# A change to a kernel

A Trainium2 kernel in raw Bass. Each change is traced through the code before it is run; then its result is given, and at the end why.

## The inputs

From the reference program:

~~~python
D_MODEL = 1024
BATCH = 1
SEQ = 256
DEPTH = 1
N_MEM = 256
ATTN_HEADS = 8
HEAD_DIM = 64
D_ATTN = ATTN_HEADS * HEAD_DIM
D_CONV = D_MODEL - D_ATTN
CONV_WIDTH = 31
Q_BLOCK = 128
MEM_HEADS = 4
MEM_HEAD_DIM = D_MODEL // MEM_HEADS
N_GROUPS = 4
EXPERTS_PER_GROUP = 8
N_EXPERTS = N_GROUPS * EXPERTS_PER_GROUP
TOP_K_IN_GROUP = 2
D_EXPERT = D_MODEL // 2
EPS = 1e-6
OFF_Q = 0
OFF_K = OFF_Q + D_ATTN
OFF_V = OFF_K + D_ATTN
OFF_F = OFF_V + D_ATTN
OFF_C = OFF_F + ATTN_HEADS
D_IN = OFF_C + 2 * D_CONV
HG_HEADS = 8
HG_DK = 128
HG_DV = 128
HG_WIDTH = HG_HEADS * HG_DK
HG_VWIDTH = HG_HEADS * HG_DV
HG_CHUNK = 64
NSA_HEADS = 16
NSA_KV = 4
NSA_GROUP = NSA_HEADS // NSA_KV
NSA_DH = 64
NSA_WIDTH = NSA_HEADS * NSA_DH
NSA_KVW = NSA_KV * NSA_DH
CMP_LEN = 32
CMP_STRIDE = 16
CMP_HIDDEN = 256
SEL_BLOCK = 64
SEL_TOPK = 16
WINDOW = 512
Q_BLOCK_2 = 64
ROPE_THETA = 500000.0
ROPE_DIM = NSA_DH // 4
D_FF = 4 * D_MODEL
PLE_DIM = 256
NEG = -1e30
N_IN = int(sum(IN_SIZES))
def setup_inputs(seed=0):
    out = dict(first_inputs(seed))
    for name, value in second_inputs(seed + 1).items():
        if name != "x":
            out[name + "_2"] = value
    return out
def setup_inputs(seed=0):
    import zlib
    import numpy as np
    out = dict(_drawn_inputs(seed))
    spreads = {}
    factors = {'b_dw': 2.804,
     'conv_ln_b': 3.82,
     'norm_mem_g': 4.055,
     'mem_norm_g': 4.771,
     'b_route_group': 21.56,
     'b_route_expert': 36.922,
     'cmp_pe_k_2': 8.0,
     'b_glu': 2.862,
     'norm_ffn_g': 8.0}
    for name, (base, spread) in spreads.items():
        noise = np.random.default_rng([zlib.crc32(name.encode()), seed]).standard_normal(out[name].shape)
        drawn = base * np.exp(spread * noise) if base else spread * noise
        out[name] = jnp.asarray(drawn.astype(out[name].dtype))
    for name, factor in factors.items():
        out[name] = (out[name] * factor).astype(out[name].dtype)
    return out
~~~

## The kernel

This version passes the check below. Parts that the changes do not touch are left out, as marked.

~~~python
from contextlib import ExitStack
import numpy as np
# ... lines 3 to 8 stand in the diff
ACT = mybir.ActivationFunctionType
AX = mybir.AxisListType
P = 128
T, D = 256, 1024
TT, KT = T // P, D // P
EPS = 1e-6
BIG = 1e30
HEADS, HEAD_DIM = 8, 64
# ... lines 17 to 32 left out
ROPE_DIM, ROPE_THETA = 16, 500000.0
# ... lines 34 to 36 left out
PAGE = 2048
# ... lines 38 to 44 left out
def shape_constants():
    cols, parts = {}, []
    def put(name, a):
        a = np.asarray(a, np.float32).reshape(P, -1)
        start = sum(x.shape[1] for x in parts)
        cols[name] = (start, start + a.shape[1])
        parts.append(a)
# ... lines 52 to 61 left out
    half = ROPE_DIM // 2
    inv = (ROPE_THETA ** (-np.arange(half) * 2.0 / ROPE_DIM)).astype(np.float32)
# ... lines 64 to 66 left out
    put("sin", to_half(np.sin(angle)))
    end = np.arange(N_CMP) * CMP_STRIDE + CMP_LEN - 1
    seen = to_half((end[None, :] <= np.arange(T)[:, None]).astype(np.float32))
    put("cmp_seen", seen)
    put("cmp_bias", (seen - 1.0) * np.float32(BIG))
    return np.concatenate(parts, 1), cols
def two_blocks_kernel(nc, d, const_cols, out):
    ctx = ExitStack()
# ... lines 75 to 80 stand in the diff
        cols = sb("cols", [P, 256])
        small = sb("small", [P, 512])
        route_w = sb("route_w", [P, KT, 36])
        route_b = sb("route_b", [P, 36])
        forget_w = sb("forget_w", [P, KT, HEADS])
        forget_b = sb("forget_b", [HEADS, 1])
        pos = sb("pos", [P, TT, EXPERTS])
        gate = sb("gate", [P, TT, EXPERTS])
        busiest = sb("busiest", [P, 1], I32)
        ps = ctx.enter_context(nc.psum_tensor("ps", [P, BANKS, 512], F32))
        sems = {}
        def sem(name):
            if name not in sems:
                sems[name] = ctx.enter_context(nc.semaphore(name))
            return sems[name]
        for b in range(BANKS):
            sem(f"bank_filled{b}"), sem(f"bank_drained{b}")
        def page(i, start=0, size=PAGE):
            if i < 12:
# ... lines 100 to 105 stand in the diff
            a, b = const_cols[name]
            return consts[:, a:b]
        ident = const("ident")
        param_col, at = {}, 0
        for name, n in PARAM_ROWS:
            param_col[name] = at
            at += n
        n_rows = at
# ... lines 114 to 120 left out
        xT = grid(page(2), KT)
# ... lines 122 to 157 left out
        nkv = ring[:, 3 * SLOT + 2 * PAGE:3 * SLOT + 2 * PAGE + TT * 1536].rearrange("p (t n) -> p t n", t=TT)
# ... lines 159 to 169 left out
        cmp_wv2 = CMP[:, 1280:1408].rearrange("p (c n) -> p c n", c=2)
        cmp_hid = CMP[:, 1408:1664]
        cmp_hidT = CMP[:, 1664:1920].rearrange("p (c n) -> p c n", c=2)
        cmp_kT = CMP[:, 1920:1980]
        cmp_v = page(13, 1024, 1024).rearrange("p (g n) -> p g n", g=NSA_KV)
        ffT = [grid(page(3 + n), KT) for n in range(4)]
        mlp_out = grid(page(7), TT)
        p_tok = grid(page(8, 0, 512), TT)
# ... lines 178 to 183 stand in the diff
        units, unit_at = [], {}
        def unit(name, src, k, n, n_slots):
            slot = len(units) % n_slots if n_slots == 6 else (len(units) - first_late) % 3
            unit_at[name] = (len(units), slot, k, n)
            units.append((name, src, slot, k, n))
        off_c = 3 * D_ATTN + HEADS
        for name, start in (("conv_g", off_c + D_CONV), ("conv_a", off_c), ("q", 0), ("k", D_ATTN), ("v", 2 * D_ATTN)):
            unit(name, rows(d["w_in"][0], KT)[:, :, start:start + 512], KT, 512, 6)
# ... lines 192 to 208 left out
        for key, w in (("branch_b", "w_branch_b_2"), ("out2_", "w_out_2")):
            for c in range(2):
                unit(f"{key}{c}", rows(d[w][0], KT)[:, :, c * 512:c * 512 + 512], KT, 512, 3)
        for c in range(8):
            unit(f"up{c}", rows(d["w_up_2"][0], KT)[:, :, c * 512:c * 512 + 512], KT, 512, 3)
        for c in range(2):
            for k in range(4):
                unit(f"down{c}{k}", rows(d["w_down_2"][0][k * D:k * D + D], KT)[:, :, c * 512:c * 512 + 512], KT, 512, 3)
# ... lines 217 to 222 stand in the diff
                before_experts = list(loads)
                loads = [v + 16 * PAIRS for v in loads]
            loads[slot] += 16
            landed_value[name] = loads[slot]
        def slot_view(slot, k, n):
            return ring[:, slot * SLOT:slot * SLOT + k * n].rearrange("p (k n) -> p k n", k=k)
        expert_w = [slot_view(expert_slot[n], *((KT, 512) if n < 4 else (4, 1024))) for n in range(6)]
        fills, unit_last_fill = {}, {}
        def filled_by(eng, name):
            n = fills[name]
            eng.wait_ge(sem(f"bank_filled{n % BANKS}"), n // BANKS + 1)
            return ps[:, n % BANKS, :]
        def drained_by(eng, *names):
            for name in names:
                n = fills[name]
                eng.wait_ge(sem(f"bank_drained{n % BANKS}"), n // BANKS + 1)
# ... lines 239 to 245 left out
        for branch, (kT, v0) in enumerate(((ksT, 768), (kwT, 1280))):
            for t in range(TT):
                for half in range(2):
                    n = len(blocks2)
                    blocks2.append(dict(
                        name=f"nsa{branch}{t}{half}", t=t, nk=P * (t + 1), n=2 + n, scale=1.0, branch=branch, half=half,
                        p=page((6, 7, 10)[n % 3], 0, HEADS * P * (t + 1)).rearrange("p (h k) -> p h k", h=HEADS),
                        pt=page((8, 12)[n % 2], 0, HEADS * P * (t + 1)).rearrange("p (n q) -> p n q", q=P),
                        q=lambda h, t=t, half=half: nq_rotT[64 * (h % 2):64 * (h % 2) + 64, 4 * half + h // 2, t * P:t * P + P],
# ... lines 255 to 260 stand in the diff
            return [stat(64 + 24 * blk["n"] + 8 * j, 8) for j in range(3)]
        with nc.Block() as block:
            @block.tensor
            def _(pe):
                def open_bank(name):
                    n = fills[name] = len(fills)
                    if n >= BANKS:
                        pe.wait_ge(sem(f"bank_drained{n % BANKS}"), n // BANKS)
                    return ps[:, n % BANKS, :]
                def close_bank(ins, name):
                    ins.then_inc(sem(f"bank_filled{fills[name] % BANKS}"), 1)
                def use(name):
                    _, slot, k, n = unit_at[name]
                    pe.wait_ge(sem(f"weights_landed{slot}"), landed_value[name])
                    return slot_view(slot, k, n)
                def feature_major(name, tag, rhs):
                    w = use(name)
                    for c in range(2):
                        bank = open_bank(f"{tag}{c}")
                        for half in range(2):
                            at = (2 * c + half) * P
                            for k in range(KT):
                                mm = nc.tensor.matmul(bank[:, half * T:half * T + T], w[:, k, at:at + P], rhs[:, k, :],
                                                      start=k == 0, stop=k == KT - 1)
                        close_bank(mm, f"{tag}{c}")
                    unit_last_fill[name] = f"{tag}1"
                def token_major(name, tag, lhs):
                    w = use(name)
                    for t in range(TT):
                        bank = open_bank(f"{tag}{t}")
# ... lines 291 to 293 left out
                        close_bank(mm, f"{tag}{t}")
                    unit_last_fill[name] = f"{tag}1"
                def transposes(tag, src):
                    for j in range(4):
                        bank = open_bank(f"{tag}{j}")
                        for k in (2 * j, 2 * j + 1):
                            for t in range(TT):
                                at = (k % 2) * T + t * P
                                mm = nc.tensor.transpose(bank[:, at:at + P], src[:, t, k * P:k * P + P], ident)
                        close_bank(mm, f"{tag}{j}")
                def turn_half(tag, src, t):
                    for f in range(2):
                        bank = open_bank(f"{tag}{t}{f}")
# ... lines 307 to 309 left out
                        close_bank(mm, f"{tag}{t}{f}")
                def half_turned(tag, t):
                    drained_by(pe, f"{tag}{t}0", f"{tag}{t}1")
                def token_pair(names, lhs, before_part):
                    w = [use(name) for name in names]
                    for t in range(TT):
                        for c, name in enumerate(names):
                            if (t, c) in before_part:
                                before_part[t, c]()
                            bank = open_bank(f"{name}{t}")
                            for k in range(KT):
                                mm = nc.tensor.matmul(bank, lhs[:, k, t * P:t * P + P], w[c][:, k, :], start=k == 0, stop=k == KT - 1)
                            close_bank(mm, f"{name}{t}")
                    for name in names:
                        unit_last_fill[name] = f"{name}1"
                def feature_pair(names, rhs, turn_second, second_turned):
                    w = [use(names[0])]
                    banks = {}
                    for t in range(TT):
                        for u, name in enumerate(names):
                            if t == 0 and u == 1:
                                turn_second()
                                w.append(use(name))
                            if t == 1 and u == 0:
                                second_turned()
                            for c in range(2):
                                if t == 0:
                                    banks[u, c] = open_bank(f"{name}{c}")
                                for half in range(2):
                                    at, to = (2 * c + half) * P, half * T + t * P
                                    for k in range(KT):
                                        mm = nc.tensor.matmul(banks[u, c][:, to:to + P], w[u][:, k, at:at + P], rhs[:, k, t * P:t * P + P],
                                                              start=k == 0, stop=k == KT - 1)
                                if t == 1:
                                    close_bank(mm, f"{name}{c}")
                    for name in names:
                        unit_last_fill[name] = f"{name}1"
# ... lines 347 to 349 left out
                def scores(blk):
                    nk = blk["nk"]
                    per = 512 // nk
                    for f in range(HEADS // per):
                        name = f"{blk['name']}S{f}"
                        bank = open_bank(name)
# ... lines 356 to 362 left out
                        close_bank(mm, name)
                def turn_probs(blk):
                    pe.wait_ge(sem("probs_ready"), blk["n"] + 1)
                    tiles = HEADS * blk["nk"] // P
                    flat = blk["p"].rearrange("p h (j k) -> p (h j) k", k=P)
                    for f in range(tiles // 4):
                        name = f"{blk['name']}T{f}"
                        bank = open_bank(name)
                        for j in range(4):
                            mm = nc.tensor.transpose(bank[:, j * P:j * P + P], flat[:, 4 * f + j, :], ident)
                        close_bank(mm, name)
                def weigh_values(blk):
                    nj = blk["nk"] // P
                    drained_by(pe, *[f"{blk['name']}T{f}" for f in range(HEADS * nj // 4)])
                    bank = open_bank(f"{blk['name']}O")
                    for n, h in enumerate(HEAD_OF):
# ... lines 379 to 381 left out
                    close_bank(mm, f"{blk['name']}O")
                pe.wait_ge(sem("consts_landed"), 16)
                pe.wait_ge(sem("params_landed"), 16 * (len(PARAM_ROWS) + 1))
                bank = open_bank("params")
                nc.tensor.transpose(bank[:, 0:n_rows], page(8, 0, P)[0:n_rows, :], ident[0:n_rows, 0:n_rows])
                close_bank(nc.tensor.transpose(bank[:, P:P + 4 * TAPS], page(8, P, P)[0:4 * TAPS, :],
# ... lines 388 to 390 left out
                feature_pair(["conv_g", "conv_a"], xT, lambda: normed_half("mixT", 1, 2), lambda: half_turned("mixT", 1))
                feature_major("q", "q", xT)
                feature_major("k", "k", xT)
                pe.wait_ge(sem("forget_landed"), 32)
                bank = open_bank("forget")
                for k in range(KT):
                    mm = nc.tensor.matmul(bank[0:HEADS, 0:T], forget_w[:, k, :], xT[:, k, :], start=k == 0, stop=k == KT - 1)
                close_bank(mm, "forget")
                token_major("v", "v", xT)
                pe.wait_ge(sem("mem_normed"), 2)
                transposes("memT", mem_normed)
                drained_by(pe, *[f"memT{j}" for j in range(4)])
                for c in range(2):
                    feature_major(f"mem_kv{c}", f"mem_k{c}", memT)
                pe.wait_ge(sem("key_bias_ready"), 1)
                drained_by(pe, "q0", "q1", "k0", "k1", "v0", "v1")
# ... lines 407 to 430 left out
                drained_by(pe, "attn1T0", "attn1T1")
# ... lines 432 to 435 left out
                drained_by(pe, "mem_q00", "mem_q01", "mem_q10", "mem_q11")
# ... lines 437 to 453 left out
                drained_by(pe, "crossT00", "crossT01", "crossT10", "crossT11")
# ... lines 455 to 461 left out
                drained_by(pe, *[f"crossO{f}" for f in range(4)])
# ... lines 463 to 484 left out
                def experts(tag, n_pairs, landed_sems, landed_base):
                    s = lambda name: sem(f"{tag}_{name}")
# ... lines 487 to 496 left out
                    def product(n, first, tiles, name):
                        for e in range(2):
                            slot = expert_slot[first + e]
                            pe.wait_ge(landed_sems[slot], landed_base[slot] + (n + 1) * 16)
# ... lines 501 to 540 left out
                landed = [sem(f"weights_landed{b}") for b in range(6)]
# ... lines 542 to 553 left out
                for c in range(2):
                    token_major(f"hg{c}", f"hg{c}", xT)
                def level(n):
                    pe.wait_ge(sem("level_ready"), n + 1)
                    if n and LEVELS[n - 1] == P:
                        src = grid(hx[n % 2], HG_HEADS)
                        for f in range(2):
                            bank = open_bank(f"level{n}_{f}")
# ... lines 562 to 564 left out
                            close_bank(mm, f"level{n}_{f}")
                        return
                    left, right = (grid(hk, HG_HEADS), grid(hq, HG_HEADS)) if n == 0 else [grid(hx[n % 2], HG_HEADS)] * 2
                    for f in range(4):
                        bank = open_bank(f"level{n}_{f}")
# ... lines 570 to 573 left out
                        close_bank(mm, f"level{n}_{f}")
                late = ["nq0", "nq1", "kv0", "kv1", "kv2", "ga0", "ga1", "gb0", "gb1"]
                for n in range(len(LEVELS) + 1):
                    token_major(late[n], late[n], xT)
                    if n == 2:
                        pe.wait_ge(sem("gates_landed"), 16)
                        bank = open_bank("sel_gates")
                        for t in range(TT):
                            for k in range(KT):
                                mm = nc.tensor.matmul(bank[:, t * 48:t * 48 + 48], xT[:, k, t * P:t * P + P], w_gates[:, k, :],
                                                      start=k == 0, stop=k == KT - 1)
                        close_bank(mm, "sel_gates")
                    level(n)
                def both_halves(key, start):
                    for f in range(2):
                        bank = open_bank(f"{key}T{f}")
# ... lines 590 to 595 left out
                        close_bank(mm, f"{key}T{f}")
                drained_by(pe, *[f"{u}{t}" for u in ("nq0", "nq1", "kv0") for t in range(TT)])
# ... lines 598 to 604 left out
                drained_by(pe, *[f"level{len(LEVELS)}_{f}" for f in range(2)])
                drained_by(pe, *[f"hi{c}{t}" for c in range(2) for t in range(TT)])
                diag = scores_diag.rearrange("p (h t q) -> p h t q", h=HG_HEADS, t=TT)
                cross = grid(scores_cross, HG_HEADS)
                for t in range(TT):
                    for f in range(2):
                        bank = open_bank(f"rec{t}{f}")
# ... lines 612 to 617 left out
                        close_bank(mm, f"rec{t}{f}")
                drained_by(pe, "kcT0", "kcT1", "vcT0", "vcT1")
                w = [use("cmp_k"), use("cmp_v")]
                bank = open_bank("cmp_hid")
# ... lines 622 to 625 left out
                close_bank(mm, "cmp_hid")
                unit_last_fill["cmp_k"] = unit_last_fill["cmp_v"] = "cmp_hid"
                drained_by(pe, *[f"nq_rotT{j}" for j in range(4)], "ksT0", "ksT1", "kwT0", "kwT1")
                scores(blocks2[0])
                scores(blocks2[1])
                drained_by(pe, "cmp_hid")
                bank = open_bank("cmp_hidT")
                for c in range(2):
                    mm = nc.tensor.transpose(bank[:, c * P:c * P + P], cmp_hid[:, c * P:c * P + P], ident)
                close_bank(mm, "cmp_hidT")
                drained_by(pe, "cmp_hidT")
                pe.wait_ge(sem("cmp_w2_landed"), 48)
                bank = open_bank("cmp_kT")
# ... lines 639 to 641 left out
                close_bank(mm, "cmp_kT")
                bank = open_bank("cmp_v")
# ... lines 644 to 647 left out
                close_bank(mm, "cmp_v")
                pe.wait_ge(sem("y_a_ready"), 1)
                transposes("y_aT", normed)
                drained_by(pe, "cmp_kT", *[f"nqT{j}" for j in range(4)])
                for t in range(TT):
                    for odd in range(2):
                        bank = open_bank(f"cmpS{t}{odd}")
# ... lines 655 to 658 left out
                        close_bank(mm, f"cmpS{t}{odd}")
                drained_by(pe, *[f"y_aT{j}" for j in range(4)])
                token_major("branch_a0", "branch_a0", y_aT)
                for t in range(TT):
                    pe.wait_ge(sem("cmp_probs_ready"), t + 1)
                    bank = open_bank(f"cmpT{t}")
# ... lines 665 to 667 left out
                    close_bank(mm, f"cmpT{t}")
                scores(blocks2[2])
                turn_probs(blocks2[0])
                drained_by(pe, "cmpT0", "cmpT1")
                pe.wait_ge(sem("cmp_v_ready"), 1)
                for t in range(TT):
                    for f in range(2):
                        bank = open_bank(f"cmpO{t}{f}")
# ... lines 676 to 678 left out
                        close_bank(mm, f"cmpO{t}{f}")
# ... lines 680 to 694 left out
                    turn_half("mergedT", mix_a, t)
                def merged_first():
                    merged(0)
                half_turned("y_bT", 0)
                token_pair(["branch_b0", "branch_b1"], y_bT,
                           {(0, 1): y_b_second, (1, 0): lambda: half_turned("y_bT", 1), (1, 1): merged_first})
                half_turned("mergedT", 0)
                token_pair(["out2_0", "out2_1"], xT, {(0, 1): lambda: merged(1), (1, 0): lambda: half_turned("mergedT", 1),
# ... lines 703 to 710 stand in the diff
                    for t in range(TT):
                        mm = nc.tensor.transpose(bank[:, k * T + t * P:k * T + t * P + P], p_tok[:, t, k * P:k * P + P], ident)
                close_bank(mm, "pT")
# ... lines 714 to 728 stand in the diff
                drained_by(pe, "pT")
                w = use("ple")
                for c in range(2):
                    for t in range(TT):
                        bank = open_bank(f"ple{c}{t}")
                        for k in range(2):
                            mm = nc.tensor.matmul(bank, pT[:, k, t * P:t * P + P], w[:, k, c * 512:c * 512 + 512], start=k == 0, stop=k == 1)
                        close_bank(mm, f"ple{c}{t}")
                unit_last_fill["ple"] = "ple11"
# ... lines 738 to 742 left out
                token_pair(["ple_gate0", "ple_gate1"], xT, {(0, 1): lambda: x_half(1), (1, 0): lambda: half_turned("pleT", 1)})
# ... lines 744 to 755 left out
            def _(dve):
                V = nc.vector
                def step(ins, name="dve_step", wait=True):
                    counted(dve, ins, name, wait)
                def drain(ins, fill, wait=False):
                    drains(dve, ins, fill, wait)
# ... lines 762 to 802 left out
                def softmax(blk):
# ... lines 804 to 810 left out
                    top, _, _ = block_stats(blk)
# ... lines 812 to 822 left out
                def inverse_sums(blk):
                    dve.wait_ge(sem("probs_ready"), blk["n"] + 1)
                    _, sums, inv = block_stats(blk)
# ... lines 826 to 832 left out
                for t in range(TT):
                    half_turned("mixT", xT, t, "norm_mix_g")
                step(V.memset(z[:, :, 0:TAPS - 1], 0.0))
                for f in range(2):
                    drained_by(dve, f"conv_g{f}")
                    bank = filled_by(dve, f"conv_a{f}")
                    for cb in (2 * f, 2 * f + 1):
                        ins = V.scalar_tensor_tensor(out=z[:, cb, TAPS - 1:ZW], in0=bank[:, (cb % 2) * T:(cb % 2) * T + T],
# ... lines 841 to 844 left out
                def convolve(taps):
                    for w in taps:
                        for cb in range(DVE_CONV):
                            dve.wait_ge(sem("dve_step"), counts["dve_step"] - DVE_CONV + 1)
                            ins = V.scalar_tensor_tensor(out=conv[:, cb, :], in0=z[:, cb, w:w + T], scalar=tap(w, cb),
# ... lines 850 to 866 left out
                step(V.tensor_tensor(log_f, tmp[:, 0, :], tmp[:, 2, :], ALU.subtract))
# ... lines 868 to 881 left out
                def attn1_out(blk):
                    t = blk["t"]
                    _, _, inv = block_stats(blk)
# ... lines 885 to 928 left out
                for t in range(TT):
                    drained_by(dve, f"crossS{t}0", f"crossS{t}1")
# ... lines 931 to 950 left out
                for t in range(TT):
# ... lines 952 to 964 left out
                    rest = r(base + 192, 32)
# ... lines 966 to 979 left out
                def experts(tag, first, n_pairs):
                    s = lambda name: sem(f"{tag}_{name}")
# ... lines 982 to 1040 left out
                e0, e1, lb, rest = stat(0, 8), stat(8, 8), stat(16, 8), stat(24, 8)
# ... lines 1042 to 1050 left out
                for c in range(2):
                    for f in range(2):
                        at = (4 * c + 2 * f) * T
                        dve.wait_ge(sem("hq_sigmoid"), 2 * c + f + 1)
                        bank = filled_by(dve, f"hq{c}{f}")
                        drain(V.scalar_tensor_tensor(out=hq[:, at:at + 512], in0=bank, scalar=P ** -0.5, in1=hx[0][:, at:at + 512],
                                                     op0=ALU.mult, op1=ALU.mult), f"hq{c}{f}", wait=True)
                drained_by(dve, "hf00", "hf01", "hf10", "hf11")
# ... lines 1059 to 1067 left out
                def level_drains(n):
                    if n and LEVELS[n - 1] == P:
                        for f in range(2):
                            bank = filled_by(dve, f"level{n}_{f}")
                            drain(V.tensor_copy(scores_cross[:, f * 512:f * 512 + 512], bank), f"level{n}_{f}")
# ... lines 1073 to 1075 left out
                    for f in range(4):
                        bank = filled_by(dve, f"level{n}_{f}")
                        dst = grid(scores_diag[:, f * 512:f * 512 + 512], 4)
                        if n == 0:
                            drain(V.tensor_tensor(dst, grid(bank, 4), wide(mask, [P, 4, P]), ALU.mult), f"level{n}_{f}", wait=True)
                        else:
                            drain(V.copy_predicated(dst, wide(mask.bitcast(U32), [P, 4, P]), grid(bank, 4)), f"level{n}_{f}", wait=True)
                half = ROPE_DIM // 2
                tmp = [grid(page(1, 256 * n, 256), TT) for n in range(4)]
                def rotate(src, dst, n):
                    for t in range(TT):
# ... lines 1087 to 1090 left out
                        a = [w[:, t, 0:n * half].rearrange("p (h e) -> p h e", e=half) for w in tmp]
                        x1, x2 = sv[:, :, 0:half], sv[:, :, half:ROPE_DIM]
# ... lines 1093 to 1096 left out
                        step(V.tensor_tensor(dv[:, :, 0:half], a[0], a[1], ALU.subtract), wait=False)
                        step(V.tensor_tensor(dv[:, :, half:ROPE_DIM], a[2], a[3], ALU.add), "rotated")
                for n, L in enumerate(LEVELS, 1):
# ... lines 1100 to 1105 left out
                    step(V.tensor_tensor(e[:, :, 0, :], mid, b[:, :, 0, :], ALU.subtract), wait=False)
                    step(V.tensor_tensor(e[:, :, 1, :], b[:, :, 1, :], mid, ALU.subtract), "exponent_ready")
# ... lines 1108 to 1111 left out
                    if n == 4:
                        dve.wait_ge(sem("gnorm_landed"), 16)
                        drained_by(dve, *[f"hg{c}{t}" for c in range(2) for t in range(TT)])
# ... lines 1115 to 1117 left out
                    if n == 5:
                        drained_by(dve, *[f"nq{c}{t}" for c in range(2) for t in range(TT)])
                        rotate(nq, nq_rot, NSA_HEADS)
                    if n in (6, 7):
                        drained_by(dve, *[f"kv{c}{t}" for c in range(3) for t in range(TT)])
# ... lines 1123 to 1125 left out
                for kv, key in enumerate("kv"):
                    for f in range(2):
                        bank = filled_by(dve, f"{key}cT{f}")
                        tokens = bank.rearrange("p (g n j u) -> p g n j u", g=2, j=8, u=2)
                        for half_ in range(2):
                            dst = windows[:, kv, half_, :, :].rearrange("p (g n) j -> p g n j", g=4)
                            for u in range(2):
                                h = slice(64 * u, 64 * u + 64)
                                pe_ = col(f"cmp_pe_{key}_2", 8 * half_, 8)[h].unsqueeze(1).unsqueeze(1)
                                ins = V.tensor_tensor(dst[h, 2 * f:2 * f + 2], tokens[h, :, half_:half_ + N_CMP, :, u],
# ... lines 1136 to 1173 left out
                for t in range(TT):
# ... lines 1175 to 1180 left out
                    step(V.tensor_tensor(live, live, wide(tops[t].unsqueeze(2), [P, NSA_HEADS, N_CMP]), ALU.subtract), "cmp_shifted")
# ... lines 1182 to 1199 left out
                def nsa_out(blk):
                    t, half_, branch = blk["t"], blk["half"], blk["branch"]
                    _, _, inv = block_stats(blk)
                    at = 16 * (branch + 1) + 8 * half_
                    in_order = inv.rearrange("p (r i) -> p r i", r=2)
                    step(V.tensor_tensor(in_order, in_order, sel_gates[:, t, at:at + 8].rearrange("p (i r) -> p r i", r=2), ALU.mult))
# ... lines 1206 to 1218 left out
                def merge(t):
                    for c in range(2):
                        bank = filled_by(dve, f"branch_b{c}{t}")
                        cut = slice(c * 512, c * 512 + 512)
# ... lines 1223 to 1225 left out
                def add_normed(src, k, t, gain, done="dve_step"):
                    scaled_norm(src, normed[:, t, :], k, t, gain, normed[:, t, :])
                    step(V.tensor_tensor(x[:, t, :], x[:, t, :], normed[:, t, :], ALU.add), done)
                for t in range(TT):
                    half_turned("y_bT", y_bT, t)
                merge(0)
                half_turned("mergedT", xT, 0)
                merge(1)
                half_turned("mergedT", xT, 1)
                dve.wait_ge(sem("gains_landed"), 48)
                for t in range(TT):
                    drained_by(dve, f"out2_0{t}", f"out2_1{t}")
# ... lines 1238 to 1249 stand in the diff
                    drained_by(dve, f"down0{t}", f"down1{t}")
                    add_normed(mlp_out, 8, t, gain_mlp, "x_ready")
                for t in range(TT):
                    half_turned("pleT", xT, t)
                for t in range(TT):
                    for c in range(2):
                        drained_by(dve, f"ple{c}{t}", f"ple_gate{c}{t}")
# ... lines 1257 to 1260 left out
            def _(act):
                S = nc.scalar
                def step(ins, name="act_step", wait=True):
                    counted(act, ins, name, wait)
                def drain(ins, fill, wait=False):
                    drains(act, ins, fill, wait)
                def half_turned(tag, dst, t, gain=None):
                    bank = filled_by(act, f"{tag}{t}0")
                    if gain is None:
                        ins = S.copy(dst[:, 0:4, t * P:t * P + P], grid(bank, 4))
# ... lines 1271 to 1274 left out
                def turned(tag, dst, gain=None):
                    for j in (0, 2):
                        bank = filled_by(act, f"{tag}{j}")
                        for k in (2 * j, 2 * j + 1):
                            src = bank[:, (k % 2) * T:(k % 2) * T + T]
                            ins = S.copy(dst[:, k, :], src) if gain is None else \
                                S.activation(dst[:, k, :], src, ACT.Copy, scale=col(gain, k))
                        drain(ins, f"{tag}{j}")
                def root(times=1):
                    for _ in range(times):
# ... lines 1285 to 1287 left out
                def exponentials(blk):
                    act.wait_ge(sem("max_ready"), blk["n"] + 1)
                    top, sums, _ = block_stats(blk)
# ... lines 1291 to 1294 left out
                def probs_turned(blk):
                    for f in range(0, HEADS * blk["nk"] // P // 4, 2):
                        bank = filled_by(act, f"{blk['name']}T{f}")
                        drain(S.copy(blk["pt"][:, 4 * f:4 * f + 4, :], grid(bank, 4)), f"{blk['name']}T{f}")
                def copy_out(fill, dst, func=ACT.Copy):
                    bank = filled_by(act, fill)
                    drain(S.activation(dst, bank, func), fill)
                root(2)
                drained_by(act, "params")
                for t in range(TT):
                    half_turned("mixT", xT, t, "norm_mix_g")
# ... lines 1306 to 1311 left out
                for f in range(2):
                    bank = filled_by(act, f"k{f}")
                    drain(S.copy(kT1[:, 2 * f:2 * f + 2, :], grid(bank, 2)), f"k{f}")
# ... lines 1315 to 1318 left out
                for t in range(TT):
                    copy_out(f"v{t}", v1[:, t, :])
# ... lines 1321 to 1323 left out
                for t in range(TT):
                    copy_out(f"mem_v0{t}", mem_v[:, t, 0:512])
# ... lines 1326 to 1332 left out
                for t in range(TT):
                    copy_out(f"mem_v1{t}", mem_v[:, t, 512:1024])
                for t in range(TT):
                    root()
                    half_turned("normT", xT, t, "norm_mem_g")
                for c in range(2):
                    bank = filled_by(act, f"mem_q{c}0")
                    drain(S.copy(qT2[:, 4 * c:4 * c + 2, :], grid(bank, 2)), f"mem_q{c}0")
# ... lines 1341 to 1350 left out
                for t in range(TT):
                    bank = filled_by(act, f"crossT{t}0")
                    drain(S.copy(prob2T[:, 0:2, :, t * P:t * P + P], bank.rearrange("p (h m q) -> p h m q", h=2, m=2)), f"crossT{t}0")
                for f in (0, 2):
                    bank = filled_by(act, f"crossO{f}")
                    drain(S.copy(oT2[:, 2 * f:2 * f + 2, :], grid(bank, 2)), f"crossO{f}")
                for t in range(TT):
                    root()
                    half_turned("ffnT", xT, t, "norm_ffn_g")
# ... lines 1360 to 1364 left out
                def experts(tag, n_pairs):
                    s = lambda name: sem(f"{tag}_{name}")
                    act.wait_ge(s("out_ready"), 2)
                    with act.Fori(0, n_pairs) as i:
# ... lines 1369 to 1371 left out
                        S.copy(hiddenT, grid(ps[:, 1, :], 4)).then_inc(s("hiddenT_ready"), 1)
                        act.wait_ge(s("spread_filled"), i + 1)
                        S.copy(spread, ps[:, 5, 0:T]).then_inc(s("spread_ready"), 1)
                        act.wait_ge(s("down_filled"), 2 * i + 2)
                        for c in range(2):
                            S.copy(expert_out[:, c * 512:c * 512 + 512], ps[:, 3 + c, :]).then_inc(s("out_ready"), 1)
# ... lines 1378 to 1382 left out
                for t in range(TT):
                    root(2)
                    if t:
                        half_turned("mix2T", xT, 0, "norm_pre_mix_2")
                half_turned("mix2T", xT, 1, "norm_pre_mix_2")
# ... lines 1388 to 1391 left out
                for c in range(2):
                    for f in range(2):
                        at = (4 * c + 2 * f) * T
                        bank = filled_by(act, f"hq{c}{f}")
                        step(S.activation(hx[0][:, at:at + 512], bank, ACT.Sigmoid), "hq_sigmoid", wait=False)
                for c in range(2):
                    for f in range(2):
                        at = (4 * c + 2 * f) * T
                        copy_out(f"hf{c}{f}", hb[:, at:at + 512], ACT.Sigmoid)
                for c in range(2):
                    for t in range(TT):
                        copy_out(f"hi{c}{t}", hv[:, t, c * 512:c * 512 + 512])
                for c in range(2):
                    for t in range(TT):
                        copy_out(f"hg{c}{t}", hg[:, t, c * 512:c * 512 + 512], ACT.Silu)
                act.wait_ge(sem("forget2_ready"), HG_HEADS)
                drained_by(act, "hq00", "hq01", "hq10", "hq11")
# ... lines 1409 to 1412 left out
                def late(n):
                    name = ["nq0", "nq1", "kv0", "kv1", "kv2", "ga0", "ga1", "gb0", "gb1"][n]
                    for t in range(TT):
# ... lines 1416 to 1424 left out
                        copy_out(f"{name}{t}", dst)
                    if n == 2:
                        bank = filled_by(act, "sel_gates")
                        drain(S.copy(sel_gates, grid(bank[:, 0:96], TT)), "sel_gates", wait=True)
# ... lines 1429 to 1432 left out
                for key, dst, n in (("nqT", nqT, 4), ("nq_rotT", nq_rotT, 4), ("ksT", ksT, 2), ("kwT", kwT, 2)):
                    for f in range(n):
                        bank = filled_by(act, f"{key}{f}")
                        drain(S.copy(dst[:, 2 * f:2 * f + 2, :], grid(bank, 2)), f"{key}{f}")
# ... lines 1437 to 1444 left out
                drain(S.copy(cmp_hidT, grid(bank[:, 0:2 * P], 2)), "cmp_hidT")
                exponentials(blocks2[1])
                drained_by(act, *[f"g{b}{c}{t}" for b in "ab" for c in range(2) for t in range(TT)])
# ... lines 1448 to 1455 left out
                for t in range(TT):
                    bank = filled_by(act, f"cmpT{t}")
                    drain(S.copy(cmp_pT[:, t, :, :], grid(bank, NSA_KV)), f"cmpT{t}")
# ... lines 1459 to 1464 left out
                half_turned("mergedT", xT, 0)
                def residual(t):
                    for c in range(2):
                        copy_out(f"out2_{c}{t}", mlp_out[:, t, c * 512:c * 512 + 512])
                        if t == 0 and c == 0:
                            half_turned("mergedT", xT, 1)
                    root(2)
# ... lines 1472 to 1484 stand in the diff
                for c in range(2):
                    for t in range(TT):
                        copy_out(f"ple{c}{t}", ple[:, t, c * 512:c * 512 + 512])
                for t in range(TT):
                    half_turned("pleT", xT, t)
                for t in range(TT):
                    for c in range(2):
                        copy_out(f"ple_gate{c}{t}", ple_gate[:, t, c * 512:c * 512 + 512], ACT.Sigmoid)
# ... lines 1493 to 1495 left out
            def _(pool):
# ... lines 1497 to 1505 left out
                for f in range(2):
                    drained_by(pool, f"conv_a{f}")
# ... lines 1508 to 1510 left out
                for w in range(1, TAPS):
                    for n, cb in enumerate(others):
                        nc.gpsimd.tensor_scalar(glu[:, cb, :], z[:, cb, w:w + T], tap(w, cb), None, ALU.mult).then_inc(sem("pool_scaled"), 1)
                    for n, cb in enumerate(others):
                        pool.wait_ge(sem("pool_scaled"), len(others) * (w - 1) + n + 1)
                        pool.wait_ge(sem("pool_added"), len(others) * (w - 1) + n + 1)
                        ins = nc.gpsimd.tensor_tensor(conv[:, cb, :], conv[:, cb, :], glu[:, cb, :], ALU.add)
# ... lines 1518 to 1534 left out
            def _(sp):
# ... lines 1536 to 1545 left out
                def load(n):
                    name, src, slot, k, w = units[n]
                    last = [m for m in range(n) if units[m][2] == slot]
                    if last and not (n >= n_early and last[-1] < n_early):
                        done = unit_last_fill[units[last[-1]][0]]
                        if isinstance(done, int):
                            sp.wait_ge(sem("down_used"), done)
                        else:
                            filled_by(sp, done)
                    sp.dma_start(slot_view(slot, k, w), src).then_inc(sem(f"weights_landed{slot}"), 16)
# ... lines 1556 to 1565 left out
                def load_pairs(tag, n_pairs, landed, first_waits):
# ... lines 1567 to 1569 left out
                    with sp.Fori(1, n_pairs) as i:
                        for which in range(6):
                            sp.wait_ge(sem(f"{tag}_{('gate', 'up', 'down')[which // 2]}_filled"), 2 * i)
                            load_expert(which, 2 * (i % PAIRS) + which % 2, landed)
                def early_done(slot):
                    last = [m for m in range(n_early) if units[m][2] == slot][-1]
                    filled_by(sp, unit_last_fill[units[last][0]])
                def experts_done(tag, n_pairs):
                    for name in ("gate", "up", "down"):
                        sp.wait_ge(sem(f"{tag}_{name}_filled"), 2 * n_pairs)
                load_pairs("moe", PAIRS, [sem(f"weights_landed{b}") for b in range(6)], early_done)
# ... lines 1581 to 1583 left out
                with sp.If(count > CAP):
                    load_pairs("more", MORE, [sem(f"more_landed{b}") for b in range(6)], lambda slot: None)
# ... lines 1586 to 1614 left out
~~~

## The check

Each version is built for the chip and then run in the instruction-level simulator with its race detector on. The run must end, and the outputs must be finite and agree with the reference within bounds. A version can fail by a data race, a semaphore race, a deadlock, NaN or inf, wrong values, a read of memory that it has not written, or a refusal by the build. The simulator fills memory that was never written with NaN and refuses most reads of bytes that still belong to an earlier tile.

## Change 1, to the kernel above

~~~diff
--- before.py
+++ after.py
@@ -3,6 +3,7 @@
 import concourse.bass as bass
 from concourse import mybir
 F32 = mybir.dt.float32
+F32R = mybir.dt.float32r
 I32 = mybir.dt.int32
 U32 = mybir.dt.uint32
 ALU = mybir.AluOpType
@@ -75,6 +76,8 @@
     with ctx:
         sb = lambda name, shape, dt=F32: ctx.enter_context(nc.sbuf_tensor(name, shape, dt))
         n_const = d["consts"].shape[1]
+        with ExitStack() as names:
+            parts_of_page = [names.enter_context(nc.sbuf_tensor(f"parts{n}", [P, PAGE], F32R)) for n in range(24)]
         ring = sb("ring", [P, 6 * SLOT])
         arena = sb("arena", [P, 12 * PAGE])
         consts = sb("consts", [P, n_const])
@@ -100,6 +103,8 @@
                 return arena[:, i * PAGE + start:i * PAGE + start + size]
             at = 3 * SLOT + (i - 12) * PAGE
             return ring[:, at + start:at + start + size]
+        def parts(i):
+            return parts_of_page[12 + i if i < 12 else i - 6][:, :]
         def grid(flat, a):
             return flat.rearrange("p (a b) -> p a b", a=a)
         def const(name):
@@ -178,6 +183,10 @@
         pT = grid(page(8, 512, 512), TT)
         ple = grid(page(9), TT)
         ple_gate = grid(page(10), TT)
+        x_high, x_rest = [grid(parts(n), KT) for n in (9, 10)]
+        ff_high = [grid(parts(14 + n), KT) for n in range(4)]
+        ff_rest = [grid(parts(3 + n), KT) for n in range(4)]
+        w_high = [grid(parts(n), KT // 2) for n in (11, 2)]
         gain_final, gain_mix = page(5, 0, 1024), page(12, 0, 1024)
         gain_mlp, gain_ple = page(12, 1024, 1024), page(13, 0, 1024)
         rows = lambda w, k: w.rearrange("(k p) n -> p k n", k=k)
@@ -217,6 +226,7 @@
         unit("ple", rows(d["w_ple_2"][0], 2), 2, D, 3)
         for c in range(2):
             unit(f"ple_gate{c}", rows(d["w_ple_gate_2"][0], KT)[:, :, c * 512:c * 512 + 512], KT, 512, 3)
+        split_units = [f"up{c}" for c in range(2, 8)] + [f"down{c}{k}" for c in range(2) for k in range(4)]
         landed_value, loads = {}, [0] * 6
         for n, (name, _, slot, _, _) in enumerate(units):
             if n == n_early:
@@ -255,6 +265,11 @@
                         k=lambda h, nk, kT=kT, half=half: kT[64 * (h % 2):64 * (h % 2) + 64, 2 * half + h // 4, 0:nk],
                         v=lambda h, j, v0=v0, half=half: nkv[:, j, v0 + (2 * half + h // 4) * 64:v0 + (2 * half + h // 4) * 64 + 64],
                         bias=False))
+        def split_half(name, h):
+            _, slot, k, n = unit_at[name]
+            return slot_view(slot, k, n)[:, 4 * h:4 * h + 4, :]
+        def rest_half(name, h):
+            return grid(parts_of_page[2 * unit_at[name][1] + h][:, :], 4)
         def stat(k, n):
             return small[:, k:k + n]
         def block_stats(blk):
@@ -703,8 +718,29 @@
                                                       (1, 1): lambda: normed_half("mlpT", 0, 9)})
                 half_turned("mlpT", 0)
                 feature_pair(["up0", "up1"], xT, lambda: normed_half("mlpT", 1, 10), lambda: half_turned("mlpT", 1))
+                def part_pairs(name, h, high, rest):
+                    pe.wait_ge(sem("rest_ready"), 2 * split_units.index(name) + h + 1)
+                    w = w_high[h], rest_half(name, h)
+                    return [(w[0], high), (w[1], high), (w[0], rest)]
                 for c in range(2, 8):
-                    feature_major(f"up{c}", f"up{c}", xT)
+                    banks = [open_bank(f"up{c}{f}") for f in range(2)]
+                    if c == 2:
+                        pe.wait_ge(sem("x_rest_ready"), 1)
+                    for h in range(2):
+                        pairs = part_pairs(f"up{c}", h, x_high, x_rest)
+                        for f in range(2):
+                            for half in range(2):
+                                at = (2 * f + half) * P
+                                for k in range(4):
+                                    for n, (w, v) in enumerate(pairs):
+                                        mm = nc.tensor.matmul(banks[f][:, half * T:half * T + T], w[:, k, at:at + P], v[:, 4 * h + k, :],
+                                                              start=h + half + k + n == 0,
+                                                              stop=h + half == 2 and k == 3 and n == 2)
+                            if h:
+                                close_bank(mm, f"up{c}{f}")
+                        if h == 0:
+                            mm.then_inc(sem("first_half_used"), 1)
+                    unit_last_fill[f"up{c}"] = f"up{c}1"
                 pe.wait_ge(sem("p_landed"), 16)
                 bank = open_bank("pT")
                 for k in range(2):
@@ -714,15 +750,19 @@
                 for c in range(2):
                     tiles = [open_bank(f"down{c}{t}") for t in range(TT)]
                     for k4 in range(4):
-                        w = use(f"down{c}{k4}")
                         if c == 0:
                             pe.wait_ge(sem("ff_ready"), 4 * k4 + 4)
-                        for t in range(TT):
-                            for k in range(KT):
-                                mm = nc.tensor.matmul(tiles[t], ffT[k4][:, k, t * P:t * P + P], w[:, k, :],
-                                                      start=k4 == 0 and k == 0, stop=k4 == 3 and k == KT - 1)
-                            if k4 == 3:
-                                close_bank(mm, f"down{c}{t}")
+                        for h in range(2):
+                            pairs = part_pairs(f"down{c}{k4}", h, ff_high[k4], ff_rest[k4])
+                            for t in range(TT):
+                                for k in range(4):
+                                    for n, (w, v) in enumerate(pairs):
+                                        mm = nc.tensor.matmul(tiles[t], v[:, 4 * h + k, t * P:t * P + P], w[:, k, :],
+                                                              start=k4 + h + k + n == 0, stop=k4 == 3 and h == 1 and k == 3 and n == 2)
+                                if k4 == 3 and h == 1:
+                                    close_bank(mm, f"down{c}{t}")
+                            if h == 0:
+                                mm.then_inc(sem("first_half_used"), 1)
                         if k4 < 3:
                             mm.then_inc(sem("down_used"), 1)
                         unit_last_fill[f"down{c}{k4}"] = f"down{c}1" if k4 == 3 else 3 * c + k4 + 1
@@ -1238,12 +1278,28 @@
                     add_normed(mlp_out, 0, t, gain_mix)
                     normalize_half(x, normed, 4, t)
                     half_turned("mlpT", xT, t, "norm_pre_mlp_2")
+                def split_rest(u, h):
+                    dve.wait_ge(sem("high_ready"), 2 * u + h + 1)
+                    w = split_half(split_units[u], h)
+                    step(V.tensor_tensor(rest_half(split_units[u], h), w, w_high[h].bitcast(F32), ALU.subtract), "rest_ready", wait=False)
+                dve.wait_ge(sem("x_high_ready"), 1)
+                step(V.tensor_tensor(x_rest, xT, x_high.bitcast(F32), ALU.subtract), "x_rest_ready")
                 for c in range(8):
-                    for f in range(2):
+                    u = max(c - 1, 0)
+                    blocks = [ffT[c // 2][:, 4 * (c % 2) + 2 * f:4 * (c % 2) + 2 * f + 2, :] for f in range(2)]
+                    highs, rests = [[part[c // 2][:, 4 * (c % 2) + 2 * f:4 * (c % 2) + 2 * f + 2, :] for f in range(2)]
+                                    for part in (ff_high, ff_rest)]
+                    for f in range(2):
+                        if c != 1:
+                            split_rest(u, f)
                         drained_by(dve, f"up{c}{f}")
-                        k = 4 * (c % 2) + 2 * f
-                        dst = ffT[c // 2][:, k:k + 2, :]
-                        step(V.tensor_tensor(dst, dst, dst, ALU.mult), "ff_ready", wait=False)
+                        step(V.tensor_tensor(blocks[f], blocks[f], blocks[f], ALU.mult), "ff_squared", wait=False)
+                    for f in range(2):
+                        dve.wait_ge(sem("ff_high_ready"), 2 * c + f + 1)
+                        step(V.tensor_tensor(rests[f], blocks[f], highs[f].bitcast(F32), ALU.subtract), "ff_ready", wait=False)
+                for u in range(7, len(split_units)):
+                    for h in range(2):
+                        split_rest(u, h)
                 bank = filled_by(dve, "pT")
                 drain(V.tensor_copy(pT, grid(bank, 2)), "pT")
                 for t in range(TT):
@@ -1472,13 +1528,39 @@
                     half_turned("mlpT", xT, t, "norm_pre_mlp_2")
                 residual(0)
                 residual(1)
+                def split_high(u, h):
+                    name = split_units[u]
+                    _, slot, _, _ = unit_at[name]
+                    act.wait_ge(sem(f"weights_landed{slot}"), landed_value[name])
+                    if h == 0 and u:
+                        act.wait_ge(sem("first_half_used"), u)
+                    if h == 1:
+                        done = unit_last_fill[split_units[u - 1] if u else "up1"]
+                        if isinstance(done, int):
+                            act.wait_ge(sem("down_used"), done)
+                        else:
+                            filled_by(act, done)
+                    step(S.copy(w_high[h], split_half(name, h)), "high_ready", wait=False)
+                drained_by(act, "mlpT00", "mlpT01", "mlpT10", "mlpT11")
+                step(S.copy(x_high, xT), "x_high_ready", wait=False)
+                act.wait_ge(sem("x_rest_ready"), 1)
                 for c in range(8):
-                    for f in range(2):
-                        k = 4 * (c % 2) + 2 * f
+                    u = max(c - 1, 0)
+                    blocks = [slice(4 * (c % 2) + 2 * f, 4 * (c % 2) + 2 * f + 2) for f in range(2)]
+                    for f in range(2):
+                        if c != 1:
+                            split_high(u, f)
                         bank = filled_by(act, f"up{c}{f}")
-                        drain(S.activation(ffT[c // 2][:, k:k + 2, :], grid(bank, 2), ACT.Relu), f"up{c}{f}")
-                copy_out("down00", mlp_out[:, 0, 0:512])
-                copy_out("down01", mlp_out[:, 1, 0:512])
+                        drain(S.activation(ffT[c // 2][:, blocks[f], :], grid(bank, 2), ACT.Relu), f"up{c}{f}")
+                    for f in range(2):
+                        act.wait_ge(sem("ff_squared"), 2 * c + f + 1)
+                        step(S.copy(ff_high[c // 2][:, blocks[f], :], ffT[c // 2][:, blocks[f], :]), "ff_high_ready", wait=False)
+                for u in range(7, len(split_units)):
+                    for h in range(2):
+                        split_high(u, h)
+                        if u == 11 and h == 0:
+                            copy_out("down00", mlp_out[:, 0, 0:512])
+                            copy_out("down01", mlp_out[:, 1, 0:512])
                 for t in range(TT):
                     copy_out(f"down1{t}", mlp_out[:, t, 512:1024])
                     root()
~~~

### Trace

1. Hunks in order.
 - `F32R` is added.
 - 24 tensors `parts0..23`, each [128, 2048] F32R, are opened and closed before `ring` and `arena` are allocated; `parts(i)` maps a page number to one of them.
 - New views: `x_high`/`x_rest` on pages 9/10, `ff_high` on 14..17, `ff_rest` on 3..6, `w_high` on 11 and 2.
 - `split_units` lists up2..up7 and the eight down units (14 names); `split_half` and `rest_half` address halves of a slot.
 - PE: up2..up7 and all down units become three products over half units, with `rest_ready`, `x_rest_ready`, `first_half_used`.
 - DVE: `split_rest`, `x_rest`, squares on `ff_squared`, rests on `ff_ready`.
 - ACT: `split_high`, `x_high`, `ff_high`; the two down0 copies move to u == 11.

2. Do the parts lie over the intended bytes? Twenty-four tensors of 8 KiB make 192 KiB. A late unit is 8 × 512 = 4096 floats, two pages, so with SLOT = 4096 the ring is 12 pages and the arena 12. Once `names` closes, ring takes parts0..11 and arena parts12..23. `parts(9)` is index 21, arena page 9. `parts(14)` is index 8, that is ring offset 8·2048 = 3·4096 + 2·2048, which is `page(14)`. `rest_half` uses 2·slot + h, slots 0..2, hence parts0..5: the second half of slot 0 starts at 4·512 = 2048, parts1. The value of SLOT stands in a left-out line, but the printed offsets agree. No extra space is held, provided closing the context frees it in stack order.

3. Are the operands legal? `S.copy` on ACT and `tensor_tensor` on DVE write F32R in SBUF from float32 inputs; the highs are read back as `.bitcast(F32)`. All three PE products have F32R on both sides with float32 PSUM output. Shapes: `w_high` [128,4,512], `split_half` [128,4,512], `x_high` [128,8,256], ff blocks [128,2,256]. Matmul N is 256 (up) or 512 (down), one bank. The rests are written through F32R views, so every F32R operand has a writer of that dtype.

4. Accumulation flags. In up2, bank f gets its start only at h = half = k = n = 0. Columns 256..511 (half 1) begin without start. The Trainium skill's PSUM page says the first flag clears the bits of the whole bank and that a write without it overwrites where a bit is clear, so half 1 begins clean. At h = 1 nothing restarts, so the sums from h = 0 survive. For down, each tile bank starts once at k4 = h = k = n = 0 and stops at k4 3, h 1, k 3, n 2. The sum is high·high + rest·high + high·rest, so only rest·rest is lost, which is small. The contraction index agrees: weight k inside half h meets feature block 4h + k.

5. Page 2 is both `xT` and `w_high[1]`. Who still reads xT when ACT first writes it? DVE reads it for `x_rest`; ACT has `act.wait_ge(sem("x_rest_ready"), 1)`. PE reads it for up0/up1; `split_high(0, 1)` takes `done = unit_last_fill["up1"]` = "up11", the last bank that `feature_pair` closes. Matmuls complete in program order, so both units are finished. From up2 on PE reads `x_high`. The pleT drains rewrite xT only after a fill that PE issues after down13.

6. `x_high` reads xT after the four `mlpT` drains, DVE's included. PE reads `x_high` after `x_rest_ready`, and DVE sets that after `x_high_ready`. Closed.

7. Reuse of `w_high[0]`. `split_high(u,0)` waits `first_half_used` ≥ u. u = 1 needs 1, from up2's h = 0; u = 6 needs 6, from up7; u = 13 needs 13, from down12. PE's half waited `rest_ready` ≥ 2u+h+1, which DVE gives after reading that high, so DVE's read is covered too. `w_high[1]`: u = 7 waits `down_used` 0·3+0+1? The predecessor of u = 7 is down00, value 1; u = 10 follows down03, so fill "down01"; u = 13 follows down12, value 6. Increments come at k4 < 3 on h = 1's last matmul: six in all. They match.

8. Weight slots: DVE overwrites a half slot with its rest after `high_ready` 2u+h+1, so ACT has read it. DMA landing reaches PE through ACT's `weights_landed` wait, then `high_ready`, then `rest_ready`. SP's reload waits for `unit_last_fill`, after PE's last read. Nothing in the printed lines calls `use` for a split unit any more.

9. Feed-forward blocks: ACT relu, drain, DVE square (`ff_squared`), ACT copy (`ff_high_ready`), DVE rest in place (`ff_ready`). DVE's read after its own square is ordered through ACT's wait on the square's semaphore. c = 0 gives ff_ready 2, c = 1 gives 4, and down00 waits 4; c = 7 gives 16, and k4 = 3 waits 16.

10. Can the three queues lock? c = 0: ACT drains up00, then waits for up11 before draining up01. up00, up01, up10, up11 are four separate banks opened before any closes, so PE reaches up11 without that drain. c = 2: ACT needs first_half_used 1; PE's up2 needs banks eight fills back (mlpT01, out2_11 if BANKS is 8), x_rest_ready, and rest_ready 1, all given by c = 0. `split_high(1,1)` then needs up21, whose h = 1 needs rest_ready 2, also given at c = 0. c = 7: down00 must land before up70 is drained; its slot was up5's, and up51 is filled by then.

11. The tail: u = 7 needs down00's h = 0, which needs ff_ready 4 and rest_ready 13, given at c = 7. PE passes the pT fill without its drain; DVE drains pT after u = 13, and PE waits for that only before `ple`, after down13. At u = 11, first_half_used 11 comes from down10, so down00/down01 fills precede the copies. The down1 tiles use other banks than down0. No cycle appears.

12. Pages 9, 10, 11 and 14..17: ple and ple_gate are written on 9 and 10 only after down; x_high and x_rest are last read at up7. `nkv` on 14..15 is done with attention. The gains sit on 12 and 13, so `ff_high` misses them. Page 5 earlier holds `gain_final`; its load wait is left out. Which tensors `x` and `normed` occupy, and what else lives on 9, 11, 16 and 17, stands in left-out lines.

13. Weighing: counts, flags, reuse waits and queue order all close. The riskiest access is ACT's write of `w_high[1]` over xT, closed by `x_rest_ready` plus `filled_by(act, done)` on up11. The remaining doubt is unseen page tenants and the builder's view of the F32R aliases. The forecast is a pass.

Verdict before the run: it passes the check (chance of passing: 77 in 100).

### Result

The version passed the check.

## Why change 1 passed

A near version failed with a data race:

~~~text
RaceCondition: Single-core race (core 0)
READ(arena) without proper synchronization with prior op WRITE(arena) which is Activation instruction #356, but this READ is only synchronized with Activation instructions through #355.
Prior Instruction I-6399 : ACT Activation wait:S[bank_filled0]>=35 out=[dt.float32@arena_set+4224:[[24576, 128], [1, 128]]] in=[dt.float32@ps_set:[[4096, 128], [1, 128]], 0, dt.float32@cols_set+40:[[256, 128], [1, 1]], 0] func=ActivationFunctionType.Copy 
Current Instruction I-6405 : ACT TensorCopy wait:S[bank_drained1]>=35 out=[dt.float32r@parts21_set:[[2048, 128], [1, 2048]]] in=[dt.float32@arena_set+4096:[[24576, 128], [1, 2048]]]  update:S[x_high_ready]++1
~~~

From that version to this one:

~~~diff
--- before.py
+++ after.py
@@ -735,5 +735,6 @@
                                     for n, (w, v) in enumerate(pairs):
                                         mm = nc.tensor.matmul(banks[f][:, half * T:half * T + T], w[:, k, at:at + P], v[:, 4 * h + k, :],
-                                                              start=h + k + n == 0, stop=h == 1 and k == 3 and n == 2)
+                                                              start=h + half + k + n == 0,
+                                                              stop=h + half == 2 and k == 3 and n == 2)
                             if h:
                                 close_bank(mm, f"up{c}{f}")
@@ -1541,5 +1542,5 @@
                             filled_by(act, done)
                     step(S.copy(w_high[h], split_half(name, h)), "high_ready", wait=False)
-                drained_by(act, "mlpT01", "mlpT11")
+                drained_by(act, "mlpT00", "mlpT01", "mlpT10", "mlpT11")
                 step(S.copy(x_high, xT), "x_high_ready", wait=False)
                 act.wait_ge(sem("x_rest_ready"), 1)
~~~

The easiest break is `S.copy(x_high, xT)`, which reads all of `xT` just after ACT's own half of the mlpT drains. The near version waited only for "mlpT01" and "mlpT11". Its message pairs ACT's write I-6399 (`bank_filled0`, arena+4224, likely the mlpT10 drain) with ACT's TensorCopy I-6405, which reads arena from +4096, waits `bank_drained1` and writes parts21. ACT had waited for the other half's drains and not for its own. The message says that synchronization reached only #355 while the write is #356. `drained_by(act, "mlpT00", "mlpT01", "mlpT10", "mlpT11")` closes it. The deciding rule is the message's: issue order on one queue does not order a read after a write.

The other differing line would have come next. With `start=h + k + n == 0` half 1 also starts at h = 0. The Trainium skill's PSUM page says that a first flag clears the written bits of the whole bank, so on the chip half 0's next product at h = 1 would overwrite its h = 0 sum. `start=h + half + k + n == 0` starts each bank once, and half 1 begins on clear bits.

The simulator pass settles nothing about the chip.

The trace in hindsight. Step 6 decided it with "after the four `mlpT` drains, DVE's included", though it did not say why ACT must wait for its own two; step 4 closed the flag risk correctly. Step 13 ranked the `w_high[1]` write over xT as riskiest, while the near version broke at the x_high read. Recounted: rest_ready 13 for down00, first_half_used 11 from down10, six `down_used` increments and `parts(9)` at index 21, which the message's parts21 matches. Steps 2, 10 and 12 rested on left-out values: SLOT, BANKS and page tenants. The pass settles, for the simulator, the doubts about the F32R aliases and the unseen tenants.

To carry over. When an added instruction reads a whole buffer that two engines filled, check that it waits for its own engine's earlier writes as well as the other's. When loops are reordered so that two column halves of one PSUM bank accumulate in turn, check that only the bank's first matmul starts it.
